# A change to a kernel

A Trainium2 kernel in Tile. Each change is traced through the code before it is run; then its result is given, and at the end why.

## The inputs

From the reference program:

~~~python
D_MODEL = 1024
BATCH = 1
SEQ = 256
DEPTH = 2
N_MEM = 256
HEAD_DIM = 64
ROPE_THETA = 500000.0
ROPE_FRACTION = 4
RMS_EPS = 1e-6
NEG_INF = -1e30
TINY = 1e-20
DSA_HEADS = 8
DSA_IDX_HEADS = 8
DSA_IDX_DIM = 32
DSA_TOPK = 256
DSA_QBLOCK = 128
MOBA_HEADS = 8
MOBA_BLOCK = 256
MOBA_TOPK = 3
MOBA_QBLOCK = 32
NSA_HEADS = 16
NSA_GROUPS = 4
NSA_CMP_LEN = 32
NSA_CMP_STRIDE = 16
NSA_SEL_LEN = 64
NSA_SEL_TOPK = 16
NSA_WINDOW = 512
NSA_QBLOCK = 32
NSA_FORCE = 1e4
MEM_HEADS = 4
MEM_HEAD_DIM = 128
D_FF = ((8 * D_MODEL + 3 * 256 - 1) // (3 * 256)) * 256
AB_SIZES = (DSA_HEADS * HEAD_DIM, HEAD_DIM, HEAD_DIM, DSA_IDX_HEADS * DSA_IDX_DIM, DSA_IDX_DIM, DSA_IDX_HEADS, MOBA_HEADS * HEAD_DIM, MOBA_HEADS * HEAD_DIM, MOBA_HEADS * HEAD_DIM)
AB_WIDTH = sum(AB_SIZES)
AB_MIX_WIDTH = (DSA_HEADS + MOBA_HEADS) * HEAD_DIM
C_SIZES = (NSA_HEADS * HEAD_DIM,) + (NSA_GROUPS * HEAD_DIM,) * 6 + (NSA_HEADS * 3,)
C_WIDTH = sum(C_SIZES)
C_MIX_WIDTH = NSA_HEADS * HEAD_DIM
def setup_inputs(seed=0):
    out = dict(first_inputs(seed))
    for name, value in second_inputs(seed + 1).items():
        if name != "x":
            out[name + "_2"] = value
    return out
def setup_inputs(seed=0):
    import zlib
    import numpy as np
    out = dict(_drawn_inputs(seed))
    spreads = {}
    factors = {'norm_mem': 8.0,
     'norm_mem_src': 8.0,
     'dsa_q_norm': 8.0,
     'dsa_k_norm': 8.0,
     'moba_q_norm': 8.0,
     'moba_k_norm': 6.549,
     'nsa_q_norm': 8.0,
     'nsa_kcmp_norm': 8.0,
     'nsa_ksel_norm': 8.0,
     'nsa_kwin_norm': 8.0,
     'nsa_cmp_pos_k': 8.0,
     'mem_q_norm': 8.0,
     'mem_k_norm': 8.0,
     'norm1_g_2': 3.481,
     'pool_scale_2': 8.0,
     'conv_b_2': 14.545,
     'rg_b_r_2': 44.74,
     'rg_b_i_2': 64.0,
     'norm2_g_2': 12.571,
     'router_group_b_2': 28.091,
     'router_expert_b_2': 44.747,
     'norm_f_g_2': 8.164}
    for name, (base, spread) in spreads.items():
        noise = np.random.default_rng([zlib.crc32(name.encode()), seed]).standard_normal(out[name].shape)
        drawn = base * np.exp(spread * noise) if base else spread * noise
        out[name] = jnp.asarray(drawn.astype(out[name].dtype))
    for name, factor in factors.items():
        out[name] = (out[name] * factor).astype(out[name].dtype)
    return out
~~~

## The kernel

This version passes the check below. Parts that the changes do not touch are left out, as marked.

~~~python
import numpy as np
from contextlib import ExitStack
import concourse.bass as bass
import concourse.tile as tile
from concourse import mybir
FT = mybir.dt.float32
FR = mybir.dt.float32r
BF = mybir.dt.bfloat16
I32 = mybir.dt.int32
AF = mybir.ActivationFunctionType
OP = mybir.AluOpType
AX = mybir.AxisListType
S = 256
D = 1024
KT = 8
EPS = 1e-6
NEG = -1e30
SENT = -3e38
# ... lines 19 to 33 left out
    def __init__(self, t):
        self.t = t
    def __getitem__(self, ix):
        p, k, c = ix
        h = self.t[0].shape[1]
        return self.t[k // h][p, k % h, c]
# ... lines 40 to 46 stand in the diff
        self.tc, self.a, self.out, self.plan, self.stop = tc, a, out, plan, stop
        self.nc = tc.nc
        self.dry = plan is None
        self.order = []
        self.n_get = 0
        self.n_dma = 0
        self.n_split = 0
        self.free = 0
# ... lines 55 to 60 left out
        if not self.dry:
            self.first_raw = next((j for j, (_, sp) in enumerate(plan) if not sp), len(plan))
    def wsrc(self, key):
        name, idx, r0, nk, c0, nc_ = key
        w = self.a[name]
        for i in idx:
            w = w[i]
        return w[r0:r0 + nk * 128, c0:c0 + nc_].rearrange("(k p) n -> p k n", p=128)
    def _dma(self, j):
        key = self.plan[j][0]
        nk, n = key[3], key[5]
        pool = self.raw if self.n0 is None or (j - self.n0) % (self.RAW + self.RAW2) >= self.RAW2 else self.raw2
        t = pool.tile([128, nk, n], FT, tag="raw", name=f"raw{j}")
        self.nc.sync.dma_start(t, self.wsrc(key))
        self.rawt[j] = t
    def _split(self, j, half):
# ... lines 77 to 81 left out
        nk, n = key[3], key[5]
        h = nk // 2
        raw = self.rawt[j][:, half * h:(half + 1) * h, :]
# ... lines 85 to 87 left out
        self.nc.vector.tensor_tensor(lo, raw, hi, op=OP.subtract)
# ... lines 89 to 94 left out
    def wget(self, name, idx, r0, nk, c0, n, split=True):
        key = (name, tuple(idx), r0, nk, c0, n)
        if self.dry:
            self.order.append((key, split))
            return (NULL, NULL) if split else NULL
        i = self.n_get
        assert self.plan[i] == (key, split), (i, self.plan[i], key)
        self.n_get += 1
        self.free = max(self.free, i - 1)
        self.prefetch(2 * i + 1 + self.AHEAD)
        return self.spl.pop(i)
# ... lines 106 to 128 left out
        self.raw2 = pool
# ... lines 130 to 166 left out
    def run(self, gen):
        for c in gen:
            self.tick(c)
    def bank(self, name="b"):
        return self.ps.tile([128, 512], FT, tag="b", name=name)
    def mm(self, out, lhsT, rhs, start, stop):
        self.nc.tensor.matmul(out, lhsT, rhs, start=start, stop=stop, skip_group_check=True)
    def mm3(self, out, xh, xl, wh, wl, start, stop):
        self.mm(out, xh, wh, start, False)
        self.mm(out, xh, wl, False, False)
        self.mm(out, xl, wh, False, stop)
    def bcast_load(self, dst, src_row, n):
        self.nc.sync.dma_start(dst, bass.AP(tensor=src_row.tensor, offset=src_row.offset, ap=[[0, 128], [1, n]])
                                 if not self.dry else NULL)
    def small_load(self, dst, src):
        self.nc.sync.dma_start(dst, src)
    def rstd(self, dst, ss, width, n):
# ... lines 184 to 198 stand in the diff
                V.tensor_tensor(o[:, hs], xf[t][:, hs], gain[:, hs], op=OP.mult)
            for h in range(2):
                hs = slice(512 * h, 512 * h + 512)
                V.tensor_scalar(o[:, hs], o[:, hs], rs[:, t:t + 1], None, op0=OP.mult)
            xs.append(o)
        return xs
    def split_T(self, xs, name, mid=None, dst=None):
        nc = self.nc
        if dst:
            hi, lo = dst
        else:
            hi = self.xt.tile([128, KT, S], FR, tag="xth", name=name + "h")
            lo = self.xt.tile([128, KT, S], FR, tag="xtl", name=name + "l")
        for t in range(2):
            for h in range(2):
                b = self.bank("xT")
                for k in range(4):
                    kk = h * 4 + k
                    nc.tensor.transpose(b[:, k * 128:(k + 1) * 128], xs[t][:, kk * 128:(kk + 1) * 128], self.ident)
                bv = b.rearrange("p (k n) -> p k n", k=4)
                dh = hi[:, 4 * h:4 * h + 4, t * 128:(t + 1) * 128]
                nc.scalar.activation(dh, bv, AF.Copy)
                nc.vector.tensor_tensor(lo[:, 4 * h:4 * h + 4, t * 128:(t + 1) * 128], bv, dh, op=OP.subtract)
            if t == 0 and mid:
                mid((hi, lo))
        return hi, lo
    def proj_x(self, xT, name, idx, c0, n, epi, nk=4):
        hi, lo = xT
        banks = [self.bank("pj0"), self.bank("pj1")]
        for c in range(KT // nk):
            wh, wl = self.wget(name, idx, c * nk * 128, nk, c0, n)
            for t in range(2):
                ts_ = slice(t * 128, (t + 1) * 128)
                for k in range(nk):
                    kk = c * nk + k
# ... lines 234 to 237 left out
    def first_proj(self, xs, hname, name, idx, c0, n, epi):
        w = [self.wget(name, idx, c * 512, 4, c0, n) for c in range(2)]
        def one(xT, t):
            ts_ = slice(t * 128, (t + 1) * 128)
# ... lines 242 to 247 left out
        xT = self.split_T(xs, hname, lambda xT: one(xT, 0))
        one(xT, 1)
        return xT
    def new_y(self):
        return [[self.bank("y"), self.bank("y")], [self.bank("y"), self.bank("y")]]
    def outp(self, y, xh, xl, name, idx, r0, nk, start, stop, ts=(0, 1), hold=None):
        if hold:
            wh, wl = hold[0]
        else:
            wh, wl = self.wget(name, idx, r0, nk, 0, D)
            if hold is not None:
                hold.append((wh, wl))
        for t in ts:
            ts_ = slice(t * 128, (t + 1) * 128)
            for h in range(2):
                hs = slice(h * 512, (h + 1) * 512)
                for k in range(nk):
                    self.mm3(y[t][h], xh(k)[:, ts_], xl(k)[:, ts_], wh[:, k, hs], wl[:, k, hs],
                             start and k == 0, stop and k == nk - 1)
                    yield 3 * 512 / 2400.0
# ... lines 268 to 275 left out
    def head_norm(self, srcs, nh, dh, gain, dst):
        nc = self.nc
        ss = self.sm.tile([128, 2, 16], FT, tag="hss", name="hss", bufs=2)
        n = nh * dh
        hv = lambda a: a.rearrange("p (h d) -> p h d", h=nh)
        for t in range(len(srcs)):
            scr = self.wk.tile([128, 512], FT, tag="hsc", name="hsc", bufs=1)
# ... lines 283 to 320 left out
    def fr(self, b):
        return b if self.dry else b.bitcast(FR)
# ... lines 323 to 353 left out
    def consts(self):
        nc, a, cp, V = self.nc, self.a, self.cp, self.nc.vector
        self.x = cp.tile([128, 2, D + 1], FT, name="x")
        self.xr = [self.x[:, t, :] for t in range(2)]
        nc.sync.dma_start(self.x[:, 0, :D], a["x"][0][0:128, :])
        self.g0 = self.gain_row("norm_mix", 0)
        nc.sync.dma_start(self.x[:, 1, :D], a["x"][0][128:256, :])
        pi_ = cp.tile([128, 2], I32, name="pi_")
        nc.scalar.dma_start(pi_, a["positions"].rearrange("b (t p) -> p (b t)", p=128))
        hp = self.hp = cp.tile([128, 1024], FT, name="hp")
        src = a["head_gains"]
        nc.scalar.dma_start(hp, bass.AP(tensor=src.tensor, offset=src.offset, ap=[[0, 128], [1, 1024]]) if not self.dry else NULL)
        self.preload()
        V.memset(self.x[:, :, D:], 0.032)
        self.mhalf = cp.tile([128, 16], FT, name="mhalf")
        V.memset(self.mhalf, -0.5)
        jp = self.jp = cp.tile([128, 128], I32, name="jp")
        nc.gpsimd.iota(jp, pattern=[[1, 128]], base=0, channel_multiplier=-1)
        self.ident = cp.tile([128, 128], FT, name="ident")
        V.tensor_scalar(self.ident, jp, 0.0, None, op0=OP.is_equal)
        self.identb = cp.tile([128, 128], BF, name="identb")
        V.tensor_scalar(self.identb, jp, 0.0, None, op0=OP.is_equal)
        self.identr = cp.tile([128, 128], FR, name="identr")
        V.tensor_copy(self.identr, self.ident)
        self.diag01 = cp.tile([128, 128], FT, name="diag01")
        V.tensor_scalar(self.diag01, jp, 0.0, None, op0=OP.is_le)
        self.caus1 = cp.tile([128, 256], FT, name="caus1")
        V.memset(self.caus1[:, :128], 0.0)
        self.diagf = self.caus1[:, 128:]
        V.tensor_scalar(self.diagf, jp, 0.0, NEG, op0=OP.is_gt, op1=OP.mult)
        self.diagb = cp.tile([128, 128], BF, name="diagb")
        V.tensor_copy(self.diagb, self.diagf)
# ... lines 386 to 392 stand in the diff
          "nsa_ksel_norm", "nsa_kwin_norm")
    def hgain(self, n):
        i = self.HG.index(n)
        return self.hp[:, 64 * i:64 * i + 64]
    TS = {"ks": "ka", "kw": "kb", "qn": "qa"}
    def tables(self, which):
        V, cp = self.nc.vector, self.tp
        cs, sn = self.cs, self.sn
        def tab(name, g, o=0, hf=8):
            C = cp.tile([128, 2, 2 * hf], FT, tag=f"rC{self.TS.get(name, name)}", name=f"rC{name}")
            Sg = cp.tile([128, 2, 2 * hf], FT, tag=f"rS{self.TS.get(name, name)}", name=f"rS{name}")
            gb = lambda c: g[:, None, c:c + hf].to_broadcast([128, 2, hf])
            c_, s_ = cs[:, :, o:o + hf], sn[:, :, o:o + hf]
            if g is None:
# ... lines 407 to 415 left out
            self.rt[name] = (C, Sg)
        def kgain(name, q, k, keep=16):
            g = cp.tile([128, 64], FT, tag=f"g{self.TS.get(name, name)}", name=f"g{name}")
            V.scalar_tensor_tensor(g, self.hgain(k), 0.125, self.hgain(q), op0=OP.mult, op1=OP.mult)
            if keep:
                V.memset(g[:, :keep], 1.0)
                k8 = cp.tile([128, 16], FT, tag="k8", name=f"k8{name}")
# ... lines 423 to 439 left out
        g = self.gp.tile([128, D], FT, tag="gain", name="gain")
        self.bcast_load(g, src, D)
        return g
    def rope_base(self, pi_):
        nc, cp, V = self.nc, self.cp, self.nc.vector
        NF = 12
# ... lines 446 to 448 left out
        fr = cp.tile([128, NF], FT, name="fr")
# ... lines 450 to 459 left out
        V.tensor_scalar(k, k, MAGIC, None, op0=OP.subtract)
# ... lines 461 to 470 left out
        V.tensor_tensor(k, k, r, op=OP.min)
# ... lines 472 to 497 left out
    def mixer_ab(self):
        nc, at = self.nc, self.at
        xs = self.norm_tok(self.xr, self.g0)
# ... lines 501 to 525 left out
        xT = self.first_proj(xs, "h0", "ab_w_in", (0,), 512, 424, epi_idx)
# ... lines 527 to 532 left out
                tmp = self.wk.tile([128, D + 1], FT, tag="xs", name="qktmp", bufs=3)[:, :D].rearrange("p (t n) -> p t n", t=2)
# ... lines 534 to 559 left out
        for t in (1, 0):
            N = 256 if t else 128
# ... lines 562 to 566 left out
                rl = self.wk.tile([128, D + 1], FT, tag="scr", name="rl", bufs=1)
# ... lines 568 to 575 left out
        for r in range(8):
            for t in range(2):
                m8 = mx[:, 2 * r + t, :]
# ... lines 579 to 590 left out
        class Unit:
# ... lines 592 to 594 left out
            def s(u):
# ... lines 596 to 615 left out
                u.nm = K.sm.tile([128, 2], FT, tag="nm", name="nm", bufs=4)
                u.sm = K.sm.tile([128, 2], FT, tag="se", name="se", bufs=4)
# ... lines 618 to 636 left out
            def c(u):
# ... lines 638 to 641 left out
                for k in range(2):
                    for w in (u0[0], u):
                        es = slice(64 * w.e, 64 * w.e + 64)
# ... lines 645 to 667 left out
    def mixer_nsa(self):
        nc, at, K, F, done = self.nc, self.at, self, self.fillers, self.done
        self.tables("nsa")
        xs = self.norm_tok(self.xr, self.gain_row("norm_mix", 1))
# ... lines 672 to 678 left out
        nc.gpsimd.iota(ip, pattern=[[-128, 2], [0, 2], [16, 15]], base=31, channel_multiplier=-1)
        nc.vector.tensor_scalar(cmpb, ip, 0.0, NEG, op0=OP.is_gt, op1=OP.mult)
# ... lines 681 to 692 left out
        def cmp_gen(j):
            s = "kv"[j]
            if True:
                wd = [self.wk.tile([128, D + 1], FT, tag="xs", name="w1d", bufs=3)[:, :D].rearrange("p (l e) -> p l e", e=64)
                      for _ in range(2)]
# ... lines 698 to 709 left out
                xg = self.wk.tile([128, D + 1], FT, tag="scr", name="xg", bufs=1)[:, :960].rearrange("p (l g n) -> p l g n", l=32, g=2)
                for q in range(2):
                    src = cs[:, :, 16 * q:16 * q + 240].rearrange("p g (n l) -> p g n l", l=16)
                    dst = xg[:, 16 * q:16 * q + 16].rearrange("p l g n -> p g n l")
# ... lines 714 to 786 left out
                tmp = self.wk.tile([128, D + 1], FT, tag="xs", name="nqt", bufs=3)[:, :D].rearrange("p (t n) -> p t n", t=2)
# ... lines 788 to 806 left out
        xT = self.first_proj(xs, "h1", "nsa_w_in", (0,), 0, 512, q0_epi)
        xh, xl = xT
# ... lines 809 to 855 left out
        class Unit:
# ... lines 857 to 859 left out
            def s(u):
# ... lines 861 to 863 left out
                N = 256 if t else 128
# ... lines 865 to 871 left out
                u.nm = K.sm.tile([128, 2], FT, tag="nm", name="nm", bufs=4)
# ... lines 873 to 884 left out
                    PTs[u.h] = K.wk.tile([128, D + 1], FT, tag="xs", name="PT", bufs=3)[:, :768].rearrange("p (r n) -> p r n", r=2)
# ... lines 886 to 899 left out
            def c(u):
# ... lines 901 to 907 left out
                es = [slice(0, 64), slice(64, 128)]
# ... lines 909 to 947 left out
        V = self.nc.vector
        ms = []
        for t in range(2):
            m = self.wk.tile([128, D + 1], FT, tag="xs", name="memx", bufs=3)
# ... lines 952 to 955 left out
    def mem_kv(self, i):
        nc, mp, V = self.nc, self.mp, self.nc.vector
# ... lines 958 to 964 left out
        def piece(c):
            wh, wl = self.wget("mem_w_kv", (i,), 0, 8, 256 * c, 256)
            b = self.bank("kv")
            for t in range(2):
                ts_ = slice(t * 128, (t + 1) * 128)
# ... lines 970 to 973 left out
            bs = [b[:, t * 256:(t + 1) * 256] for t in range(2)]
# ... lines 975 to 990 left out
    def mem_attn(self, i):
        nc, at, K = self.nc, self.at, self
        xs = self.norm_tok(self.xr, self.gain_row("norm_mem", i))
# ... lines 994 to 1011 left out
        hold = [[], []]
        class Unit:
            def __init__(u, h, t):
                u.h, u.t = h, t
            def s(u):
# ... lines 1017 to 1020 left out
                u.nm = K.sm.tile([128, 2], FT, tag="nm", name="nm", bufs=4)
                u.sm = K.sm.tile([128, 2], FT, tag="se", name="se", bufs=4)
# ... lines 1023 to 1035 left out
            def c(u):
                ts_ = slice(u.t * 128, (u.t + 1) * 128)
# ... lines 1038 to 1052 left out
    def ffn(self, i):
        nc, at = self.nc, self.at
        g = self.gain_row("norm_ffn", i)
        xs = self.norm_tok(self.xr, g)
        xh, xl = self.split_T(xs, "hf")
# ... lines 1058 to 1060 left out
        for j in range(NG):
            if True:
                bs = [self.bank("gu"), self.bank("gu")]
# ... lines 1064 to 1080 left out
            if j == NG - 1:
                two = (prev, cur)
                hold = [[], []]
# ... lines 1084 to 1093 left out
    def block2(self):
        nc, at, wk = self.nc, self.at, self.wk
        xs = self.norm_tok(self.xr, self.gain_row("norm1_g_2", 0))
# ... lines 1097 to 1100 left out
        rw = at.tile([128, 2, 8, 64], FT, name="rw")
# ... lines 1102 to 1105 left out
        V = nc.vector
        V.tensor_scalar(s0, lam, -1.0, None, op0=OP.mult)
        V.tensor_tensor(s1, s0, lam, op=OP.min)
        nc.scalar.activation(s1, s1, AF.Exp)
        V.tensor_scalar(s2, s1, 2.0, None, op0=OP.add)
        V.reciprocal(s2, s2)
        V.tensor_tensor(s1, s1, s2, op=OP.mult)
        V.tensor_tensor(s2, s1, s1, op=OP.mult)
# ... lines 1114 to 1117 left out
        V.tensor_tensor(s3, s3, s1, op=OP.mult)
        V.tensor_scalar(s0, s0, 0.0, None, op0=OP.max)
        V.scalar_tensor_tensor(s0, s3, 2.0, s0, op0=OP.mult, op1=OP.add)
        V.tensor_scalar(s1, s0, 8.0, None, op0=OP.mult)
# ... lines 1122 to 1124 left out
        nc.gpsimd.iota(ic, pattern=[[0, 4], [1, 16]], base=1, channel_multiplier=0, allow_small_or_imprecise_dtypes=True)
# ... lines 1126 to 1128 left out
        xh, xl = self.split_T(xs, "hz")
        def wst(name, c0, nk, epi, mh=None, ml=None, per=2):
# ... lines 1131 to 1154 left out
        def gates(c):
            for m in (2 * c, 2 * c + 1):
                b = self.bank("rg")
                for j in range(2):
                    for e in range(2):
                        es = slice(64 * e, 64 * e + 64)
# ... lines 1161 to 1173 left out
        u = w4(wk.tile([128, D + 1], FT, tag="xs", name="pu", bufs=3))
# ... lines 1175 to 1184 left out
        V.tensor_tensor(flat(i_), flat(i_), flat(xc), op=OP.mult)
        V.tensor_tensor(flat(a2), flat(r_), flat(r_), op=OP.mult)
        V.scalar_tensor_tensor(flat(T_), flat(a2), 1.0, flat(T_), op0=OP.add, op1=OP.mult)
        nc.scalar.activation(flat(T_), flat(T_), AF.Sqrt)
        V.tensor_tensor(flat(T_), flat(T_), flat(i_), op=OP.mult)
# ... lines 1190 to 1192 left out
        A = w4(wk.tile([128, D + 1], FT, tag="xs", name="pA", bufs=3))
        B = w4(wk.tile([128, D + 1], FT, tag="scr", name="pB", bufs=1))
# ... lines 1195 to 1208 left out
        def pool_mm():
            for g in range(4):
# ... lines 1211 to 1215 left out
                nc.scalar.activation(yah[:, g, :], t, AF.Copy)
                V.tensor_tensor(yal[:, g, :], t, yah[:, g, :], op=OP.subtract)
        def act_evac(dst, fn):
            def mk(c):
                def epi(q, b):
                    nc.scalar.activation(dst[:, 2 * c:2 * c + 2, :], v2(b), fn)
# ... lines 1222 to 1229 left out
        V.tensor_tensor(flat(hs), flat(hs), flat(gate), op=OP.mult)
        nc.scalar.activation(flat(yh), flat(hs), AF.Copy)
        V.tensor_tensor(flat(yl), flat(hs), flat(yh), op=OP.subtract)
# ... lines 1233 to 1241 left out
        mg = at.tile([128, 8, S], FT, tag="T", name="mg")
        for c in range(2):
            def epi(q, b, c=c):
                o = slice(4 * c + 2 * q, 4 * c + 2 * q + 2)
                V.tensor_tensor(mg[:, o, :], ga[:, o, :], v2(b), op=OP.mult)
            wst("proj_a_2", 512 * c, 4, epi, yah, yal, per=4)
# ... lines 1248 to 1255 stand in the diff
                    V.tensor_tensor(t, gb[:, o, :], v2(b), op=OP.mult)
                    V.tensor_tensor(mg[:, o, :], mg[:, o, :], t, op=OP.add)
# ... lines 1258 to 1385 stand in the diff
                b = self.bank("xg")
                for kk in range(2):
                    k = 2 * k2 + kk
# ... lines 1389 to 1395 stand in the diff
                if k2 % 2:
                    V.tensor_copy(xg[:, 2 * k2:2 * k2 + 2, :], ov)
# ... lines 1398 to 1413 stand in the diff
                    w = [self.wget(nm, (0, e0 + e), 512 * c, 4, 0, 512, split=False) for e in range(2)]
                    for k in range(4):
                        for e in range(2):
                            self.mm(o[es[e], :], xg[:, 4 * c + k, sl[e]], w[e][:, k, :], c == 0 and k == 0, c == 1 and k == 3)
            hg = mo.tile([128, 512], FT, tag="hg", name="hg", bufs=2)
# ... lines 1419 to 1458 stand in the diff
        rv = nc.values_load(cnti[0:1, 0:1], min_val=0, max_val=S)
# ... lines 1460 to 1478 stand in the diff
                        w = ow().rearrange("p (k n) -> p k n", k=2)
                        nc.sync.dma_start(w, self.wsrc((nm, (0, e), 256 * c, 2, 0, 512)))
                        for k in range(2):
# ... lines 1482 to 1508 stand in the diff
        P = lambda name, **k: tc.tile_pool(name=name, **k)
        with ExitStack() as ctx:
            E = ctx.enter_context
            self.cp = E(P("cp", bufs=1))
            self.sm = E(P("sm", bufs=2))
            self.gp = E(P("gp", bufs=1))
# ... lines 1515 to 1518 left out
            if not self.front(P):
                for t in range(2):
                    self.nc.sync.dma_start(self.out[0][t * 128:(t + 1) * 128, :], self.x[:, t, :D])
                return
            with P("mo", bufs=1, reuse_waits="tile") as self.at, P("raw2", bufs=self.RAW2, reuse_waits="tile") as raw2:
                self.open_raw2(raw2)
                self.moe()
    def front(self, P):
        with P("wk", bufs=2) as self.wk, P("xt", bufs=2) as self.xt, P("split", bufs=self.NSPLIT) as self.split:
# ... lines 1528 to 1545 left out
            with P("at", bufs=1) as self.at:
                self.block2()
                self.g2 = self.gain_row("norm2_g_2", 0)
# ... lines 1549 to 1551 left out
def body(tc, a, out, stop=None):
# ... lines 1553 to 1558 left out
_INS = ['x', 'mem', 'positions', 'norm_mix', 'norm_mem', 'norm_mem_src', 'norm_ffn', 'ab_w_in', 'ab_w_out',
        'nsa_w_in', 'nsa_w_out', 'mem_w_q', 'mem_w_kv', 'mem_w_o', 'ffn_w_in', 'ffn_w_out', 'norm1_g_2', 'w_in_2',
        'proj_a_2', 'proj_b_2', 'w_out_2', 'norm2_g_2', 'exp_w_gate_2', 'exp_w_up_2', 'exp_w_down_2', 'norm_f_g_2']
def layout(inputs):
    I = {k: np.asarray(v) for k, v in inputs.items()}
    out = {n: np.ascontiguousarray(I[n]) for n in _INS}
    out["head_gains"] = np.concatenate([I[n].reshape(-1) for n in Kern.HG + ("mem_q_norm", "mem_k_norm")])
    out["cmp_w1"] = np.ascontiguousarray(np.stack(
        [I[f"nsa_cmp_w1_{s}"][0].reshape(32, 64, 64).transpose(1, 0, 2) for s in "kv"]))
    out["cmp_w2"] = np.ascontiguousarray(np.stack([I[f"nsa_cmp_w2_{s}"][0] for s in "kv"], axis=1))
    out["cmp_pos"] = np.ascontiguousarray(np.stack([I[f"nsa_cmp_pos_{s}"][0].T for s in "kv"], axis=1))
    rows = [I["conv_w_2"][0, j] for j in range(4)] + [I[n][0] for n in ("conv_b_2", "rg_b_r_2", "rg_b_i_2", "rg_lambda_2")]
    rows.append(np.concatenate([I["pool_scale_2"][0]] * 2))
    out["chan_params"] = np.ascontiguousarray(np.stack(rows).reshape(9, 8, 128).transpose(2, 0, 1))
    out["pool_w_t"] = np.ascontiguousarray(I["pool_w_2"][0].transpose(1, 0, 2))
    rg = np.stack([I["rg_w_r_2"][0], I["rg_w_i_2"][0]]).reshape(2, 8, 2, 64, 64)
# ... lines 1575 to 1581 stand in the diff
    from concourse.bass_utils import run_bass_kernel_spmd as _run
    nc = _bacc.Bacc("TRN2", target_bir_lowering=False, num_devices=1)
    arrays, args = {}, {}
    for name, arr in layout(inputs).items():
        arrays[f"in_{name}_dram"] = arr
        args[name] = nc.dram_tensor(f"in_{name}_dram", arr.shape, mybir.dt.from_np(arr.dtype),
                                    kind="ExternalInput").ap()
    out = nc.dram_tensor("out_0_dram", (1, S, D), FT, kind="ExternalOutput").ap()
# ... lines 1590 to 1593 left out
~~~

## The check

Each version is built for the chip and then run in the instruction-level simulator with its race detector on. The run must end, and the outputs must be finite and agree with the reference within bounds. A version can fail by a data race, a semaphore race, a deadlock, NaN or inf, wrong values, a read of memory that it has not written, or a refusal by the build. The simulator fills memory that was never written with NaN and refuses most reads of bytes that still belong to an earlier tile. Tile gives a tile its slot at its first write; tiles of one tag take their slots in the order in which the code first writes them, while other ready work may be reordered; a deadlock over slots is found when the kernel is built.

## Change 1, to the kernel above

~~~diff
--- before.py
+++ after.py
@@ -40,7 +40,7 @@
 class Kern:
     MANUAL = ()
     RAW = 3
-    RAW2 = 9
+    RAW2 = 11
     AHEAD = 2
     NSPLIT = 4
     def __init__(self, tc, a, out, plan, stop=None):
@@ -184,15 +184,15 @@
         nc = self.nc
         nc.gpsimd.tensor_scalar(dst, ss, 1.0 / width, EPS, op0=OP.mult, op1=OP.add)
         nc.gpsimd.tensor_tensor(dst, dst, self.mhalf[:, :n], op=OP.pow)
-    def norm_tok(self, xf, gain, outs=None):
+    def norm_tok(self, xf, gain, outs=None, scr=None):
         nc, V = self.nc, self.nc.vector
         ss = self.sm.tile([128, 2], FT, tag="nss", name="nss", bufs=2)
         rs = self.sm.tile([128, 2], FT, tag="nrs", name="nrs", bufs=2)
         xs = []
         for t in range(2):
             o = outs[t] if outs else self.wk.tile([128, D + 1], FT, tag="xs", name="xs", bufs=3)
-            scr = self.wk.tile([128, D + 1], FT, tag="scr", name="scr", bufs=1)
-            nc.scalar.activation(scr, xf[t], AF.Square, scale=1.0 / 32, accum_out=ss[:, t:t + 1])
+            junk = scr if scr else self.wk.tile([128, D + 1], FT, tag="scr", name="scr", bufs=1)
+            nc.scalar.activation(junk, xf[t], AF.Square, scale=1.0 / 32, accum_out=ss[:, t:t + 1])
             nc.gpsimd.tensor_tensor(rs[:, t:t + 1], ss[:, t:t + 1], self.mhalf[:, :1], op=OP.pow)
             for h in range(2):
                 hs = slice(512 * h, 512 * h + 512)
@@ -386,7 +386,8 @@
         self.rope_base(pi_)
         self.tables("ab")
         self.rwt = cp.tile([128, KT, 20], FT, name="rwt")
-        self.rb = cp.tile([20, 1], FT, name="rb")
+        self.rb = cp.tile([1, 20], FT, name="rb")
+        self.warm = cp.tile([128, 1], FT, name="warm")
         nc.sync.dma_start(self.rwt, a["router_w"])
         nc.sync.dma_start(self.rb, a["router_b"])
     HG = ("dsa_q_norm", "dsa_k_norm", "moba_q_norm", "moba_k_norm", "nsa_q_norm", "nsa_kcmp_norm",
@@ -1248,8 +1249,12 @@
         mh = self.xt.tile([128, 8, S], FR, tag="xth", name="mgh")
         ml = self.xt.tile([128, 8, S], FR, tag="xtl", name="mgl")
         y = None
-        for c in range(5):
-            if c < 4:
+        hold = [[], []]
+        def out2(q, ts=(0, 1), hold=None):
+            self.run(self.outp(y, lambda k: mh[:, 2 * q + k, :], lambda k: ml[:, 2 * q + k, :],
+                               "w_out_2", (0,), 256 * q, 2, q == 0, q == 3, ts, hold))
+        for c in range(4):
+            if True:
                 def epi(q, b, c=c):
                     o = slice(2 * c, 2 * c + 2)
                     t = at.tile([128, 2, S], FT, tag="gt", name="gt", bufs=1)
@@ -1258,128 +1263,89 @@
                     nc.scalar.activation(mh[:, o, :], mg[:, o, :], AF.Copy)
                     V.tensor_tensor(ml[:, o, :], mg[:, o, :], mh[:, o, :], op=OP.subtract)
                 wst("proj_b_2", 256 * c, 8, epi, yh, yl)
-            if c >= 1:
-                q = c - 1
-                if y is None:
-                    y = self.new_y()
-                self.run(self.outp(y, lambda k: mh[:, 2 * q + k, :], lambda k: ml[:, 2 * q + k, :],
-                                   "w_out_2", (0,), 256 * q, 2, q == 0, q == 3))
+            if c == 1:
+                y = self.new_y()
+            if 1 <= c < 3:
+                out2(c - 1)
+        for t in range(2):
+            for q in (2, 3):
+                out2(q, (t,), hold[q - 2])
         self.resid(y)
+        nc.scalar.activation(self.warm, ml[:, 7, 0:1], AF.Exp, scale=0.0)
     CAP = 64
     def moe(self):
         nc, mo, V = self.nc, self.at, self.nc.vector
-        self.wk = mo
-        two = lambda tag: [mo.tile([128, D], FT, tag=tag, name=tag, bufs=2) for _ in range(2)]
-        xs = self.norm_tok(self.xr, self.g2, two("ywl"))
+        g4 = self.g4 = lambda name, dt=FT: mo.tile([128, D + 1], dt, tag="g4", name=name, bufs=4)
+        xs = self.norm_tok(self.xr, self.g2, [g4("xs0"), g4("xs1")], g4("junk"))
         h2h = mo.tile([128, 2, D], FR, name="h2h")
         h2l = mo.tile([128, 2, D], FR, name="h2l")
-        rwh = mo.tile([128, KT, 20], FR, name="rwh")
-        rwl = mo.tile([128, KT, 20], FR, name="rwl")
-        rwt, rb = self.rwt, self.rb
-        nc.scalar.activation(rwh, rwt, AF.Copy)
-        V.tensor_tensor(rwl, rwt, rwh, op=OP.subtract)
+        rw = mo.tile([128, KT, 40], FR, name="rw")
+        nc.scalar.activation(rw[:, :, 0:20], self.rwt, AF.Copy)
+        V.tensor_tensor(rw[:, :, 20:40], self.rwt, rw[:, :, 0:20], op=OP.subtract)
+        one = mo.tile([1, 128], FT, name="one")
+        V.memset(one, 1.0)
         jt = mo.tile([128, 128], BF, name="jt")
-        V.tensor_scalar(jt, self.jp, 0.0, None, op0=OP.is_gt)
+        V.tensor_scalar(jt, self.jp, 0.0, None, op0=OP.is_ge)
         onesb = mo.tile([128, 128], BF, name="onesb")
         V.memset(onesb, 1.0)
         io = mo.tile([128, 64], FT, name="io")
-        nc.gpsimd.iota(io, pattern=[[1, 64]], base=0, channel_multiplier=0, allow_small_or_imprecise_dtypes=True)
+        nc.gpsimd.iota(io, pattern=[[1, 64]], base=1, channel_multiplier=0, allow_small_or_imprecise_dtypes=True)
         c4 = mo.tile([128, 4], FT, name="c4")
         nc.gpsimd.iota(c4, pattern=[[-1, 4]], base=4, channel_multiplier=0, allow_small_or_imprecise_dtypes=True)
-        xh, xl = self.split_T(xs, "h2", dst=[mo.tile([128, KT, S], FR, tag="xg", name="h2T", bufs=2) for _ in range(2)])
-        for t in range(2):
-            nc.scalar.activation(h2h[:, t, :], xs[t], AF.Copy)
-            V.tensor_tensor(h2l[:, t, :], xs[t], h2h[:, t, :], op=OP.subtract)
-        b = self.bank("rt")
-        for k in range(KT):
-            self.mm3(b[:20, :256], rwh[:, k, :], rwl[:, k, :], xh[:, k, :], xl[:, k, :], k == 0, k == KT - 1)
-        lgT = mo.tile([20, S], FT, name="lgT")
-        nc.scalar.activation(lgT, b[:20, :256], AF.Identity, bias=rb)
-        b = self.bank("rt2")
-        for t in range(2):
-            nc.tensor.transpose(b[:, t * 20:(t + 1) * 20], lgT[:, t * 128:(t + 1) * 128], self.ident[:20, :20])
-        lg = mo.tile([128, 2, 20], FT, name="lg")
-        V.tensor_copy(lg, b[:, :40].rearrange("p (t n) -> p t n", t=2))
         sm = lambda n, *s: mo.tile([128, *s], FT, name=n)
-        gm, Z, rz = sm("gm", 2), sm("Z", 2), sm("rz", 2)
-        ge, oh = sm("ge", 2, 4), sm("oh", 2, 4)
+        wkr, r8 = sm("wkr", 2, 24), sm("r8", 2, 8)
+        V.memset(wkr[:, :, 16:], -2e38)
+        V.memset(r8, -2e38)
+        lb = self.bank("rt")
+        lv = lb[:, :80].rearrange("p (t n) -> p t n", t=2)
+        def logits(xT, t):
+            ts_ = slice(t * 128, (t + 1) * 128)
+            self.mm(lv[:, t, 0:20], one, self.rb, t == 0, False)
+            for k in range(KT):
+                self.mm(lv[:, t, :], xT[0][:, k, ts_], rw[:, k, :], False, False)
+                self.mm(lv[:, t, 0:20], xT[1][:, k, ts_], rw[:, k, 0:20], False, k == KT - 1)
+            nc.scalar.activation(h2h[:, t, :], xs[t][:, :D], AF.Copy)
+            V.tensor_tensor(h2l[:, t, :], xs[t][:, :D], h2h[:, t, :], op=OP.subtract)
+        xT = self.split_T(xs, "h2", lambda xT: logits(xT, 0),
+                          [mo.tile([128, KT, S], FR, tag="xg", name="h2T", bufs=2) for _ in range(2)])
+        logits(xT, 1)
+        lg = sm("lg", 2, 20)
+        V.tensor_copy(lg, lv[:, :, 20:40])
+        V.tensor_tensor(lg, lg, lv[:, :, 0:20], op=OP.add)
+        gm, gx, Z, rz = sm("gm", 2), sm("gx", 2), sm("Z", 2), sm("rz", 2)
+        ge, oh, pen = sm("ge", 2, 4), sm("oh", 2, 4), sm("pen", 2, 4)
         bc4 = lambda a: a[:, :, None].to_broadcast([128, 2, 4])
         V.tensor_reduce(gm, lg[:, :, 0:4], axis=AX.X, op=OP.max)
         V.tensor_tensor(ge, lg[:, :, 0:4], bc4(gm), op=OP.subtract)
         nc.scalar.activation(ge, ge, AF.Exp)
-        V.tensor_reduce(Z, ge, axis=AX.X, op=OP.add)
-        V.reciprocal(rz, Z)
-        V.tensor_scalar(oh, ge, 1.0, None, op0=OP.is_equal)
-        V.tensor_tensor(oh, oh, c4[:, None, :].to_broadcast([128, 2, 4]), op=OP.mult)
-        V.tensor_reduce(gm, oh, axis=AX.X, op=OP.max)
-        V.tensor_tensor(oh, oh, bc4(gm), op=OP.is_equal)
-        V.tensor_scalar(oh, oh, -1.0, -NEG, op0=OP.add, op1=OP.mult)
-        wkr = sm("wkr", 2, 24)
-        V.memset(wkr[:, :, 16:], -2e38)
-        V.tensor_tensor(wkr[:, :, 0:16].rearrange("p t (g e) -> p t g e", g=4),
-                        lg[:, :, 4:20].rearrange("p t (g e) -> p t g e", g=4),
-                        oh[:, :, :, None].to_broadcast([128, 2, 4, 4]), op=OP.add)
-        m8, r8 = sm("m8", 2, 8), sm("r8", 2, 8)
-        V.memset(r8, -2e38)
-        A, ex, comb = sm("A", 2, 24), sm("ex", 2, 16), sm("comb", 2, 16)
+        V.scalar_tensor_tensor(oh, ge, 1.0, c4[:, None, :].to_broadcast([128, 2, 4]), op0=OP.is_equal, op1=OP.mult)
+        V.tensor_reduce(gx, oh, axis=AX.X, op=OP.max)
+        V.tensor_tensor(pen, oh, bc4(gx), op=OP.is_lt)
+        V.scalar_tensor_tensor(wkr[:, :, 0:16].rearrange("p t (g e) -> p t g e", g=4),
+                               pen[:, :, :, None].to_broadcast([128, 2, 4, 4]), NEG,
+                               lg[:, :, 4:20].rearrange("p t (g e) -> p t g e", g=4), op0=OP.mult, op1=OP.add)
+        m8 = sm("m8", 2, 8)
+        rp, ex, comb = sm("rp", 2, 24), sm("ex", 2, 16), sm("comb", 2, 16)
+        A = mo.tile([128, 2, 16], BF, name="A")
         for t in range(2):
             V.max(out=m8[:, t, :], in_=wkr[:, t, :])
         V.tensor_copy(r8[:, :, 0:2], m8[:, :, 0:2])
         for t in range(2):
-            V.match_replace(out=A[:, t, :], in_to_replace=r8[:, t, :], in_values=wkr[:, t, :], imm_value=SENT)
-        V.tensor_scalar(A, A, SENT, None, op0=OP.is_equal)
-        A16 = A[:, :, 0:16]
-        V.tensor_tensor(ex, wkr[:, :, 0:16], m8[:, :, 0:1].to_broadcast([128, 2, 16]), op=OP.subtract)
-        nc.scalar.activation(ex, ex, AF.Exp)
-        V.tensor_tensor(ex, ex, A16, op=OP.mult)
-        V.tensor_reduce(Z, ex, axis=AX.X, op=OP.add)
-        V.reciprocal(Z, Z)
-        V.tensor_tensor(Z, Z, rz, op=OP.mult)
-        V.tensor_tensor(comb, ex, Z[:, :, None].to_broadcast([128, 2, 16]), op=OP.mult)
-        Ab = mo.tile([128, 2, 16], BF, name="Ab")
-        V.tensor_copy(Ab, A16)
+            V.match_replace(out=rp[:, t, :], in_to_replace=r8[:, t, :], in_values=wkr[:, t, :], imm_value=SENT)
+        V.tensor_scalar(A, rp[:, :, 0:16], SENT, None, op0=OP.is_equal)
         b = self.bank("pos")
-        self.mm(b[:, 0:16], jt, Ab[:, 0, :], True, True)
-        self.mm(b[:, 16:32], onesb, Ab[:, 0, :], False, False)
-        self.mm(b[:, 16:32], jt, Ab[:, 1, :], False, True)
-        self.mm(b[:, 32:48], onesb, Ab[:, 0, :], False, False)
-        self.mm(b[:, 32:48], onesb, Ab[:, 1, :], False, True)
-        posm = sm("posm", 2, 16)
-        V.scalar_tensor_tensor(posm, b[:, :32].rearrange("p (t n) -> p t n", t=2), 1.0, A16, op0=OP.add, op1=OP.mult)
-        V.tensor_scalar(posm, posm, -1.0, None, op0=OP.add)
-        cnt = sm("cnt", 1)
-        V.tensor_reduce(cnt, b[:, 32:48], axis=AX.X, op=OP.max)
-        cnti = mo.tile([128, 1], I32, name="cnti")
-        V.tensor_copy(cnti, cnt)
-        Dm = mo.tile([128, 2, 16, 64], FR, name="Dm")
-        for t in range(2):
-            V.tensor_tensor(Dm[:, t], io[:, None, :].to_broadcast([128, 16, 64]),
-                            posm[:, t, :, None].to_broadcast([128, 16, 64]), op=OP.is_equal)
-        DT = mo.tile([128, 8, S], FR, name="DT")
-        cmh = mo.tile([128, 2, 16], FR, name="cmh")
-        cml = mo.tile([128, 2, 16], FR, name="cml")
-        V.tensor_copy(cmh, comb)
-        V.tensor_tensor(cml, comb, cmh, op=OP.subtract)
-        pair = lambda t, p: Dm[:, t, 2 * p:2 * p + 2, :].rearrange("p e s -> p (e s)")
-        cwS = sm("cwS", 8)
-        def dispatch_T():
-            for q in range(4):
-                b = self.bank("dT")
-                br = b.bitcast(FR) if not self.dry else b
-                for p in range(2):
-                    for t in range(2):
-                        c = p * 256 + t * 128
-                        nc.tensor.transpose(br[:, c:c + 128], pair(t, 2 * q + p), self.identr)
-                nc.scalar.activation(DT[:, 2 * q:2 * q + 2, :], b.rearrange("p (k n) -> p k n", k=2), AF.Copy)
-            b = self.bank("cw")
-            for p in range(8):
-                o = b[:, p * 16:(p + 1) * 16]
-                for t in range(2):
-                    self.mm(o, pair(t, p), cmh[:, t, :], p == 0 and t == 0, False)
-                    self.mm(o, pair(t, p), cml[:, t, :], False, t == 1)
-            V.tensor_copy(cwS[0:64, :], b[0:64, 0:127:18])
-            V.tensor_copy(cwS[64:128, :], b[64:128, 1:128:18])
-        xgs = {}
+        self.mm(b[:, 0:16], jt, A[:, 0, :], True, True)
+        self.mm(b[:, 16:32], onesb, A[:, 0, :], False, False)
+        self.mm(b[:, 16:32], jt, A[:, 1, :], False, True)
+        self.mm(b[:, 32:48], onesb, A[:, 0, :], False, False)
+        self.mm(b[:, 32:48], onesb, A[:, 1, :], False, True)
+        pos = sm("pos", 2, 16)
+        V.tensor_tensor(pos, b[:, :32].rearrange("p (t n) -> p t n", t=2), A, op=OP.mult)
+        Ds, xgs = {}, {}
+        def one_hot(q):
+            d = Ds[q] = mo.tile([128, 2, 4, 64], FR, tag="Dm", name="Dm", bufs=2)
+            V.tensor_tensor(d, io[:, None, None, :].to_broadcast([128, 2, 4, 64]),
+                            pos[:, :, 4 * q:4 * q + 4, None].to_broadcast([128, 2, 4, 64]), op=OP.is_equal)
         def gather(q):
             xg = mo.tile([128, KT, 256], FT, tag="xg", name="xg", bufs=2)
             for k2 in range(4):
@@ -1389,7 +1355,7 @@
                     ks = slice(k * 128, (k + 1) * 128)
                     o = b[:, kk * 256:(kk + 1) * 256]
                     for t in range(2):
-                        d = Dm[:, t, 4 * q:4 * q + 4, :].rearrange("p e s -> p (e s)")
+                        d = Ds[q][:, t].rearrange("p e s -> p (e s)")
                         self.mm(o, h2h[:, t, ks], d, t == 0, False)
                         self.mm(o, h2l[:, t, ks], d, False, t == 1)
                 ov = b.rearrange("p (k n) -> p k n", k=2)
@@ -1398,16 +1364,47 @@
                 else:
                     nc.scalar.activation(xg[:, 2 * k2:2 * k2 + 2, :], ov, AF.Copy)
             xgs[q] = xg
+        one_hot(0)
         gather(0)
-        self.overflow(h2h, h2l, comb, posm, cnti)
-        dispatch_T()
+        V.tensor_reduce(Z, ge, axis=AX.X, op=OP.add)
+        V.reciprocal(rz, Z)
+        V.tensor_tensor(ex, wkr[:, :, 0:16], m8[:, :, 0:1].to_broadcast([128, 2, 16]), op=OP.subtract)
+        nc.scalar.activation(ex, ex, AF.Exp)
+        V.tensor_tensor(ex, ex, A, op=OP.mult)
+        V.tensor_reduce(Z, ex, axis=AX.X, op=OP.add)
+        V.reciprocal(Z, Z)
+        V.tensor_tensor(Z, Z, rz, op=OP.mult)
+        V.tensor_tensor(comb, ex, Z[:, :, None].to_broadcast([128, 2, 16]), op=OP.mult)
+        cm = mo.tile([128, 2, 2, 16], FR, name="cm")
+        V.tensor_copy(cm[:, 0], comb)
+        V.tensor_tensor(cm[:, 1], comb, cm[:, 0], op=OP.subtract)
+        cnt = sm("cnt", 1)
+        V.tensor_reduce(cnt, b[:, 32:48], axis=AX.X, op=OP.max)
+        cnti = mo.tile([128, 1], I32, name="cnti")
+        V.tensor_copy(cnti, cnt)
+        cwS = sm("cwS", 8)
+        def back(p):
+            d = lambda t: Ds[p // 2][:, t, 2 * (p % 2):2 * (p % 2) + 2, :].rearrange("p e s -> p (e s)")
+            b = self.bank("dT")
+            for t in range(2):
+                nc.tensor.transpose(self.fr(b)[:, t * 128:(t + 1) * 128], d(t), self.identr)
+            DT = mo.tile([128, S], FR, tag="DT", name="DT", bufs=2)
+            nc.scalar.activation(DT, b[:, :256], AF.Copy)
+            b = self.bank("cw")
+            for t in range(2):
+                for j in range(2):
+                    self.mm(b[:, 0:2], d(t), cm[:, j, t, 2 * p:2 * p + 2], t == 0 and j == 0, t == 1 and j == 1)
+            V.tensor_copy(cwS[0:64, p:p + 1], b[0:64, 0:1])
+            V.tensor_copy(cwS[64:128, p:p + 1], b[64:128, 1:2])
+            return DT
+        self.overflow(h2h, h2l, comb, pos, cnti)
         y = self.new_y()
+        es = [slice(0, 64), slice(64, 128)]
         for p in range(8):
             e0, q = 2 * p, p // 2
             xg = xgs[q]
             o0 = (p % 2) * 128
             sl = [slice(o0, o0 + 64), slice(o0 + 64, o0 + 128)]
-            es = [slice(0, 64), slice(64, 128)]
             gb, ub = self.bank("g"), self.bank("u")
             for nm, o in (("exp_w_gate_2", gb), ("exp_w_up_2", ub)):
                 for c in range(2):
@@ -1419,40 +1416,41 @@
             nc.scalar.activation(hg, gb, AF.Silu)
             V.tensor_tensor(hg, hg, ub, op=OP.mult)
             if p % 2 == 0 and q < 3:
+                one_hot(q + 1)
                 gather(q + 1)
+            DT = back(p)
             tb = self.bank("hT")
             for k in range(4):
                 nc.tensor.transpose(tb[:, k * 128:(k + 1) * 128], hg[:, k * 128:(k + 1) * 128], self.ident)
             hT = mo.tile([128, 4, 128], FT, tag="hT", name="hT", bufs=2)
             V.tensor_copy(hT, tb.rearrange("p (k n) -> p k n", k=4))
             yb = [self.bank("yd"), self.bank("yd")]
-            for c in range(2):
-                w = [self.wget("exp_w_down_2", (0, e0 + e), 256 * c, 2, 0, D, split=False) for e in range(2)]
-                for k in range(2):
+            nk = 1 if p == 7 else 2
+            for c in range(4 // nk):
+                w = [self.wget("exp_w_down_2", (0, e0 + e), 128 * nk * c, nk, 0, D, split=False) for e in range(2)]
+                for k in range(nk):
+                    kk = nk * c + k
                     for h in range(2):
                         for e in range(2):
-                            self.mm(yb[h][es[e], :], hT[:, 2 * c + k, es[e]], w[e][:, k, h * 512:(h + 1) * 512],
-                                    c == 0 and k == 0, c == 1 and k == 1)
-            yw = mo.tile([128, D], FT, tag="yw", name="yw", bufs=1)
-            ywh = mo.tile([128, D], FR, tag="ywh", name="ywh", bufs=2)
-            ywl = mo.tile([128, D], FR, tag="ywl", name="ywl", bufs=2)
+                            self.mm(yb[h][es[e], :], hT[:, kk, es[e]], w[e][:, k, h * 512:(h + 1) * 512], kk == 0, kk == 3)
+            yw, ywh, ywl = g4("yw"), g4("ywh", FR), g4("ywl", FR)
             for h in range(2):
                 hs = slice(h * 512, (h + 1) * 512)
                 nc.scalar.activation(yw[:, hs], yb[h], AF.Copy, scale=cwS[:, p:p + 1])
                 V.tensor_copy(ywh[:, hs], yw[:, hs])
                 V.tensor_tensor(ywl[:, hs], yw[:, hs], ywh[:, hs], op=OP.subtract)
             for t in range(2):
-                d = DT[:, p, t * 128:(t + 1) * 128]
+                d = DT[:, t * 128:(t + 1) * 128]
                 for h in range(2):
                     hs = slice(h * 512, (h + 1) * 512)
                     self.mm(y[t][h], d, ywh[:, hs], p == 0, False)
                     self.mm(y[t][h], d, ywl[:, hs], False, p == 7)
         self.resid(y)
         g = self.gain_row("norm_f_g_2")
-        xs = self.norm_tok(self.xr, g, two("ywl"))
+        xs = self.norm_tok(self.xr, g, [g4("xs0"), g4("xs1")], g4("junk"))
         for t in range(2):
-            nc.sync.dma_start(self.out[0][t * 128:(t + 1) * 128, :], xs[t])
-    def overflow(self, h2h, h2l, comb, posm, cnti):
+            nc.sync.dma_start(self.out[0][t * 128:(t + 1) * 128, :], xs[t][:, :D])
+    def overflow(self, h2h, h2l, comb, pos, cnti):
         nc, tc, V = self.nc, self.tc, self.nc.vector
         if self.dry:
             return
@@ -1460,19 +1458,19 @@
         mo = self.at
         with tc.If(rv > self.CAP):
             cov = mo.tile([128, 2, 16], FT, name="cov")
-            V.scalar_tensor_tensor(cov, posm, float(self.CAP), comb, op0=OP.is_ge, op1=OP.mult)
+            V.scalar_tensor_tensor(cov, pos, float(self.CAP), comb, op0=OP.is_gt, op1=OP.mult)
             xf = mo.tile([128, KT, S], FT, tag="xg", name="oxf", bufs=2)
             for t in range(2):
-                x = mo.tile([128, D], FT, tag="yw", name="oh2", bufs=1)
+                x = self.g4("oh2")[:, :D]
                 V.tensor_tensor(x, h2h[:, t, :], h2l[:, t, :], op=OP.add)
                 for h in range(2):
                     b = self.bank("oT")
                     for k in range(4):
                         nc.tensor.transpose(b[:, k * 128:(k + 1) * 128], x[:, h * 512 + k * 128:h * 512 + (k + 1) * 128], self.ident)
                     V.tensor_copy(xf[:, 4 * h:4 * h + 4, t * 128:(t + 1) * 128], b.rearrange("p (k n) -> p k n", k=4))
-            ow = lambda: mo.tile([128, D], FT, tag="ywl", name="ow", bufs=2)
+            ow = lambda: self.g4("ow")[:, :D]
             for e in range(16):
-                res = []
+                hg = [mo.tile([128, 512], FT, tag="hg", name="ohg", bufs=2) for _ in range(2)]
                 for nm in ("exp_w_gate_2", "exp_w_up_2"):
                     bs = [self.bank("og"), self.bank("og")]
                     for c in range(4):
@@ -1482,27 +1480,29 @@
                             for t in range(2):
                                 self.mm(bs[t], xf[:, 2 * c + k, t * 128:(t + 1) * 128], w[:, k, :],
                                         c == 0 and k == 0, c == 3 and k == 1)
-                    res.append(bs)
-                hT = mo.tile([128, 2, 512], FT, tag="ywh", name="ohT", bufs=2)
+                    for t in range(2):
+                        if nm == "exp_w_gate_2":
+                            nc.scalar.activation(hg[t], bs[t], AF.Silu)
+                        else:
+                            V.tensor_tensor(hg[t], hg[t], bs[t], op=OP.mult)
+                hT = self.g4("ohT")[:, :D].rearrange("p (t n) -> p t n", t=2)
                 for t in range(2):
-                    hg = mo.tile([128, 512], FT, tag="hg", name="ohg", bufs=2)
-                    nc.scalar.activation(hg, res[0][t], AF.Silu)
-                    V.tensor_tensor(hg, hg, res[1][t], op=OP.mult)
                     b = self.bank("oT")
                     for k in range(4):
-                        nc.tensor.transpose(b[:, k * 128:(k + 1) * 128], hg[:, k * 128:(k + 1) * 128], self.ident)
+                        nc.tensor.transpose(b[:, k * 128:(k + 1) * 128], hg[t][:, k * 128:(k + 1) * 128], self.ident)
                     V.tensor_copy(hT[:, t, :], b)
-                ys = self.new_y()
-                for c in range(4):
-                    w = ow()
-                    nc.sync.dma_start(w, self.wsrc(("exp_w_down_2", (0, e), 128 * c, 1, 0, D))[:, 0, :])
+                for h in range(2):
+                    ys = [self.bank("oy"), self.bank("oy")]
+                    for c in range(2):
+                        w = ow().rearrange("p (k n) -> p k n", k=2)
+                        nc.sync.dma_start(w, self.wsrc(("exp_w_down_2", (0, e), 256 * c, 2, 512 * h, 512)))
+                        for k in range(2):
+                            kk = 2 * c + k
+                            for t in range(2):
+                                self.mm(ys[t], hT[:, t, kk * 128:(kk + 1) * 128], w[:, k, :], kk == 0, kk == 3)
                     for t in range(2):
-                        for h in range(2):
-                            self.mm(ys[t][h], hT[:, t, c * 128:(c + 1) * 128], w[:, h * 512:(h + 1) * 512], c == 0, c == 3)
-                for t in range(2):
-                    for h in range(2):
                         xv = self.x[:, t, h * 512:(h + 1) * 512]
-                        V.scalar_tensor_tensor(xv, ys[t][h], cov[:, t, e:e + 1], xv, op0=OP.mult, op1=OP.add)
+                        V.scalar_tensor_tensor(xv, ys[t], cov[:, t, e:e + 1], xv, op0=OP.mult, op1=OP.add)
     def emit(self):
         tc = self.tc
         self.done = set()
@@ -1575,7 +1575,7 @@
     out["rg_w_t"] = np.ascontiguousarray(rg.transpose(2, 3, 0, 1, 4).reshape(128, 2, 8, 64))
     rwt = np.concatenate([I["router_group_w_2"][0], I["router_expert_w_2"][0]], axis=1)
     out["router_w"] = np.ascontiguousarray(rwt.reshape(8, 128, 20).transpose(1, 0, 2))
-    out["router_b"] = np.concatenate([I["router_group_b_2"][0], I["router_expert_b_2"][0]])[:, None].copy()
+    out["router_b"] = np.concatenate([I["router_group_b_2"][0], I["router_expert_b_2"][0]])[None].copy()
     return out
 def kernel(**inputs):
     import concourse.bacc as _bacc
~~~

### Trace

1. The diff, in order.
- `RAW2` 9 to 11: two more slots in pool `raw2`, and the modulus in `_dma` becomes 14.
- `norm_tok` takes `scr` in place of the `wk` tile of tag `scr`.
- `rb` becomes [1, 20]; new `warm` [128, 1]; `layout` gives `router_b` as (1, 20).
- `block2`: the output projection is regrouped through `out2` and `hold`, then a dummy Exp is written to `warm`.
- `moe`: tag `g4` (4 slots, D+1 wide) replaces `ywl`, `yw`, `ywh`, `scr`. Logits are token-major in one bank. Ranks become inclusive. `Dm` and `DT` become per-step tiles, and `back(p)` replaces `dispatch_T`.
- Down weights use `nk = 1` at p=7.
- `overflow`: new tile tags, earlier evacuation, and a down product per column half.

2. Space. `raw2` grows by 2 × [128, 4, 512] fp32 = 16384 B. In `mo`, what goes is `ywl` 8192, `scr` 4100, `rwh`+`rwl` 1280, `lgT` 1024, `Dm` 8192, `DT` 8192, `yw` 4096 and `ywh` 8192, 43268 B in all. What comes is `g4` about 16512, `rw` 1280, `one` 512, `Dm` 2×2048, `DT` 2×1024, 24448 B in all. The saving of about 18.8 KB exceeds 16.4 KB, so the MoE phase does not grow. `cp` grows by under 150 B; its total with the front pools cannot be formed.

3. `block2` loop. c=0: `wst` only. c=1: `y` is made, `out2(0)`. c=2: `out2(1)`. c=3: `wst` only. Then t=0 runs q=2, 3 and t=1 runs q=2, 3. Does `hold[q - 2]`, an empty list, break `outp`? `if hold:` is false, so `wget` runs, and `if hold is not None` appends. At t=1 `hold[0]` exists, so no second `wget`. `start` is q==0 and `stop` is q==3, each bank getting q=0..3 in order. Inside `out2` the parameter shadows the outer list, but the caller indexes the outer one.

4. Is the q=2 split still alive at t=1? `wget` of q=3 at index i takes `free` to at least i−1, the index of q=2. What `free` bounds lies in the left-out lines that hold `prefetch`. `ffn` holds two weights by the same calls, but that alone closes nothing; it stays a small doubt.

5. `warm`: `exp(0 * ml)`, with `ml[:, 7, 0:1]` written by c=3's epilogue (`o` = 6:8). Nobody reads `warm`, and its values are finite.

6. `norm_tok`: order of first writes in `g4` is junk, xs0, xs1, three of four slots. `junk = scr if scr else ...` takes the truth of a tile object. If that were false, `self.wk` would name a closed pool, since `self.wk = mo` is gone. An object without its own truth method is true; the class is not printed. `xf[t]` and `junk` are both D+1 wide, so shapes agree. Outputs are written in 0:1024 only, and later reads use `[:, :D]` or transposes up to column 1024, so the unwritten column is never read.

7. Logits bank. t=0: `self.mm(lv[:, t, 0:20], one, self.rb, t == 0, False)` has start. K=1, M=128, N=20, both fp32, both on partition 0; `one` is set by memset and `rb` by the DMA in `consts`. The start clears the bits of the whole bank, as the Trainium skill's PSUM page states. k=0 on columns 0:40 without start adds to the bias in 0:20 and overwrites 20:40. Then `xT[1]` with `rw[:, k, 0:20]` adds. t=1 finds columns 40:80 clear: the bias overwrites 40:60, and k=0 overwrites 60:80. Sum of halves: bias + xh·wh + xl·wh + xh·wl, the earlier three products.

8. Columns 20:40 never get a stop flag. The same page says the flag has no observable effect, and `mm` passes `skip_group_check=True`. The bank has no second start, and the reads come after t=1: `tensor_copy(lg, ...)` and then an add, with one PSUM input each.

9. Does the K=1 matmul collide as another row tile? K=128 uses row group 0 too, so it overlaps that group's rows, and matmuls complete in program order by the TensorE page. No pair of disjoint row tiles writes this bank.

10. Routing. `pen` = 1 where `oh < gx`; c4 = 4,3,2,1 breaks ties for the first group. `pen * NEG + lg` equals the old penalty. Its operands have three free dims on `scalar_tensor_tensor`, more than other printed uses. Can they be encoded? `pen` strides are (4,1,0), which fold to [1,8],[0,4]; `wkr` folds to [24,2],[1,16]; `lg` to [20,2],[1,16]. Each has a two-dim form; whether the builder folds or already allows three is not shown. The Trainium skill does not give this layout. A residual risk of refusal.

11. Ranks. `jp[p, j] = j − p`, so `jt` with is_ge counts tokens up to and including j. `pos` = count × A: 0 for unselected, 1 upward for selected. `io` starts at 1 and ends at 64, so zeros match nothing, and ranks 65 and up drop out of `Ds`. Overflow takes `pos > 64`: consistent. `A` in bf16 holds 0 and 1 exactly; sums accumulate in fp32. The `pos` bank starts once, and 16:48 begin on clear bits.

12. Moved reads. `cnt` reads `b[:, 32:48]` after `gather(0)`; `gather` binds its own local `b`, so the outer name is still the pos bank. `ge` is not overwritten after Exp, so the later `Z` is right. `gx` is separate from `gm`. `comb`, `cm` and `cnti` are written before `overflow` and `back`.

13. `one_hot(q)`: `pos[:, :, 4q:4q+4, None]` with strides 16,1,0 needs three free dims in `tensor_tensor`, which has three 3-D patterns by the Trainium skill's scalar operand page. Legal.

14. `Dm` slots, 2. p=0: Ds[0] live, Ds[1] written. p=1: `back(1)` is the last reader of Ds[0]. p=2: Ds[2] takes that slot while Ds[1] is live. p=4: Ds[3] after `back(3)`. p=7 reads Ds[3]. `xg`: hi, lo, xg0, the conditional `oxf`, xg1; xg2 at p=2 follows xg0's last read at p=1. No circular wait.

15. `back(p)`: out [128, 2] = one-hotᵀ · combine for experts 2p and 2p+1. Rows 0:64 take column 0 and rows 64:128 take column 1, matching `cwS`. Four matmuls, one start, high and low parts of both t. N=2 float32r operands are 8 bytes wide, and each is produced as FR. `DT` uses 128 × 256 and the uses read t·128: in bounds.

16. `g4` in the main loop: p=0 takes three slots; p=1's yw takes the fourth, ywh and ywl take slots already read. `yw` depends only on `yb` and `cwS`; no wait returns to a later tile. PSUM in p≥1: y holds four banks, and g, u, the `xg` banks of `gather` at p=2 and p=4, dT, cw, hT and two yd each get evacuated before the following ones need them, given eight banks.

17. Down weights at p=7: c = 0..3, rows 128c, kk = c, start at 0, stop at 3. Earlier p: kk = 2c + k. The dry pass records the same keys, so the assertion in `wget` holds.

18. `overflow`: hg holds two tiles of two slots until the transposes. `hT` [128, 2, 512] is one `g4` slot, two `oh2` tiles are dead after their transposes, and `ow` rotates. For half h the DMA takes columns 512h, 512 wide, rows 256c: the view (2, 512) fits 1024, and kk reaches 3. Each x half is added once per expert.

19. Weighing. No printed line yields a fault. The riskiest new access is the shared logits bank, closed by the single start `t == 0` and clear bits beyond. Residual doubts are refusals: the three-dim `scalar_tensor_tensor`, a tile's truth value and unseen prefetch with 14 slots. A pass is forecast.

Verdict before the run: it passes the check (chance of passing: 77 in 100).

### Result

The version passed the check.

## Why change 1 passed

A near version deadlocked:

~~~text
DeadlockException: Deadlock detected!
Tile Dm_13246 (needed by I-13247, InstTensorTensor from kernel.py::1347) is waiting for a slot of tag 'Dm' (without tag= or offset=, a tile's tag is its name) of pool 'mo' (bufs=2); all of that tag's slots are held by Dm_11006, Dm_12973.
Tile oT_11246 (needed by I-11240, BassTileConditionalBlock from kernel.py::1460) is waiting for a slot of tag 'b' of pool 'ps' (bufs=8); only 4 of that tag's slots are held (by y_10953, y_10954, y_10955, y_10956), but this control-flow block can't start until as many are free as its body uses.
[cut]
~~~

From that version to this one:

~~~diff
--- before.py
+++ after.py
@@ -1398,4 +1398,5 @@
             V.tensor_copy(cwS[64:128, p:p + 1], b[64:128, 1:2])
             return DT
+        self.overflow(h2h, h2l, comb, pos, cnti)
         y = self.new_y()
         es = [slice(0, 64), slice(64, 128)]
@@ -1445,6 +1446,4 @@
                     self.mm(y[t][h], d, ywh[:, hs], p == 0, False)
                     self.mm(y[t][h], d, ywl[:, hs], False, p == 7)
-            if p == 1:
-                self.overflow(h2h, h2l, comb, pos, cnti)
         self.resid(y)
         g = self.gain_row("norm_f_g_2")
~~~

The version holds because `self.overflow(h2h, h2l, comb, pos, cnti)` is called before `y = self.new_y()`. No `y` accumulator then holds a bank when the conditional block starts. The earlier banks have readers that precede the block: `lg` reads `rt`, `pos` and `cnt` read the pos bank, and the copies in `gather(0)` read the `xg` banks.

The near version called it at the end of p=1, after the first matmuls into `y`. Its message says the block waits for tag `b`, with only four of eight slots held, all by `y`, because it "can't start until as many are free as its body uses". So the body needs more than the four that are free. `y` is released only after `self.resid(y)`, which needs p=2 to 7, behind the block: a cycle.

The `Dm` line is a consequence. By tile numbers, `Dm_11006` follows `y_10956`, so the held tiles are likely `Ds[1]` and `Ds[2]`, and the waiting one `Ds[3]`. `back(3)`, which would end the use of `Ds[1]`, is stuck behind the block.

The kernel before change 1 also called `overflow` ahead of `new_y`. The near version yields no program, so nothing of it reaches a chip.

The trace in hindsight. The pass was reached without the decisive check. Step 16 counts banks in the main loop and step 18 walks the overflow body, but neither asks how many banks the conditional block needs at its start, nor notes that it stands before `new_y`. Step 14's slot order agrees with the two-slot `Dm` rotation, and step 2's sums recount to 43268, 24448 and 18820 B. Step 4 rested on the left-out `prefetch`, step 6 on a tile's truth value, and step 10 on operand encoding. The result settles these for build and simulator, and step 2's unformed space total too. Step 19 ranked the logits bank as riskiest, where the near version broke elsewhere.

To carry over. When a conditional block is moved in Tile code, compare the slots its body needs, per tag, with the tiles held across it: an accumulator that is released only after the block can leave it waiting for ever.
